# A change to a kernel

A Trainium2 kernel in Tile. Each change is traced through the code before it is run; then its result is given, and at the end why.

## The inputs

From the reference program:

~~~python
D_MODEL = 2048
BATCH = 1
SEQ = 256
DEPTH = 1
HEAD_DIM = 128
ATTN_WIDTH = D_MODEL // 2
N_ATTN_HEADS = ATTN_WIDTH // HEAD_DIM
CONV_WIDTH = D_MODEL - ATTN_WIDTH
CONV_K = 3
IN_WIDTH = 3 * ATTN_WIDTH + 3 * CONV_WIDTH
D_FF = ((8 * D_MODEL // 3 + 255) // 256) * 256
N_MOD = 9
Q_BLOCK = 128
FFN_RES = 0.5
EPS = 1e-6
kernel_name = "hymba_stickbreak_shortconv_macaron_adaln"
_drawn_inputs = setup_inputs
def setup_inputs(seed: int = 0) -> dict:
    key = jax.random.key(seed)
    ks = jax.random.split(key, 13)
    f32 = jnp.float32
    def nrm(k, shape, scale):
        return jax.random.normal(k, shape, f32) * scale
    return {
        "x": nrm(ks[0], (BATCH, SEQ, D_MODEL), 1.0),
        "c": nrm(ks[1], (BATCH, D_MODEL), 1.0),
        "w_ada": nrm(ks[2], (DEPTH, D_MODEL, N_MOD * D_MODEL), 0.5 * D_MODEL ** -0.5),
        "b_ada": nrm(ks[3], (DEPTH, N_MOD * D_MODEL), 0.02),
        "w1_gu": nrm(ks[4], (DEPTH, D_MODEL, 2 * D_FF), D_MODEL ** -0.5),
        "w1_down": nrm(ks[5], (DEPTH, D_FF, D_MODEL), D_FF ** -0.5),
        "w_in": nrm(ks[6], (DEPTH, D_MODEL, IN_WIDTH), D_MODEL ** -0.5),
        "q_norm_w": 1.0 + nrm(ks[7], (DEPTH, HEAD_DIM), 0.02),
        "k_norm_w": 1.0 + nrm(ks[8], (DEPTH, HEAD_DIM), 0.02),
        "conv_w": nrm(ks[9], (DEPTH, CONV_K, CONV_WIDTH), CONV_K ** -0.5),
        "w_out": nrm(ks[10], (DEPTH, D_MODEL, D_MODEL), D_MODEL ** -0.5),
        "w2_gu": nrm(ks[11], (DEPTH, D_MODEL, 2 * D_FF), D_MODEL ** -0.5),
        "w2_down": nrm(ks[12], (DEPTH, D_FF, D_MODEL), D_FF ** -0.5),
    }
def setup_inputs(seed=0):
    import zlib
    import numpy as np
    out = dict(_drawn_inputs(seed))
    spreads = {}
    factors = {'q_norm_w': 28.813, 'k_norm_w': 25.244}
    for name, (base, spread) in spreads.items():
        noise = np.random.default_rng([zlib.crc32(name.encode()), seed]).standard_normal(out[name].shape)
        drawn = base * np.exp(spread * noise) if base else spread * noise
        out[name] = __import__('jax').numpy.asarray(drawn.astype(out[name].dtype))
    for name, factor in factors.items():
        out[name] = (out[name] * factor).astype(out[name].dtype)
    return out
~~~

## The kernel

This version passes the check below.

~~~python
import math
from collections import deque
from contextlib import ExitStack
import concourse.bass as bass
import concourse.tile as tile
from concourse import mybir
from concourse._compat import with_exitstack
from concourse.masks import make_identity
F32 = mybir.dt.float32
F32R = mybir.dt.float32r
AF = mybir.ActivationFunctionType
ALU = mybir.AluOpType
AX = mybir.AxisListType
P = 128
T = 256
D = 2048
KD = D // P
FF = 5632
H = 8
HD = 128
AW = 1024
EPS = 1e-6
NEG = -1.0e30
NRAW = 5
AHEAD = 4
NT2 = 6
W0, W1, W2, W3, W4 = 1.0, 0.5, 1.0, 1.0, 0.0
CUT = -1
GO = 6
ATT0 = 4
QP = 4
ST = 2
DB, DQ, DS, DL, DT = 1, 1, 0, 0, 0
OUT = 3
LAG = 0
CB = 2
CW = CB * P
PE_KS = (3, 7, 11)
KEEP = 2
LAST = (0, 1, 4, 5, 2, 3, 6, 7, 10, 8, 9)
SET_A = (0, 1, 2, 3, 10)
SET_B = (4, 5, 6, 7, 8, 9)
GROUPS = ((0, 6), (6, 11))
class Kern:
    def __init__(self, ctx, tc, x, c, w_ada, b_ada, w1_gu, w1_down, w_in, q_norm_w, k_norm_w,
                 conv_w, w_out, w2_gu, w2_down, out):
        self.tc, self.nc = tc, tc.nc
        self.x, self.c, self.out = x[0], c, out[0]
        self.w_ada, self.b_ada = w_ada[0], b_ada
        self.w1_gu, self.w1_down, self.w2_gu, self.w2_down = w1_gu[0], w1_down[0], w2_gu[0], w2_down[0]
        self.w_in, self.w_out = w_in[0], w_out[0]
        self.qn_w, self.kn_w, self.conv_w = q_norm_w, k_norm_w, conv_w[0]
        pool = lambda name, bufs, **kw: ctx.enter_context(tc.tile_pool(name=name, bufs=bufs, **kw))
        self.const = pool("const", 1)
        self.big = pool("big", 6)
        self.rawp = pool("rawp", NRAW)
        self.hip = pool("hip", AHEAD + 1)
        self.lop = pool("lop", AHEAD + 1)
        self.adap = pool("adap", 1)
        self.ev = pool("ev", 2)
        self.t2 = pool("t2", NT2)
        self.small = pool("small", 2)
        self.psA = pool("psA", 6, space=bass.MemoryType.PSUM)
        self.psM = pool("psM", 2, space=bass.MemoryType.PSUM)
        self.n = 0
        self.later = deque()
        self.soft = deque()
        self.have = set()
    def nm(self, s):
        self.n += 1
        return f"{s}_{self.n}"
    def tmp(self):
        return self.t2.tile([P, 520], F32, tag="t2", name=self.nm("t2"))
    def misc(self):
        return self.psM.tile([P, 512], F32, tag="m", name=self.nm("m"))
    def acc(self):
        return [self.psA.tile([P, 512], F32, tag="acc", name=self.nm("acc")) for _ in range(2)]
    def bigt(self, dt=F32R):
        return self.big.tile([P, 4, 2, T], dt, tag="big", name=self.nm("big"))
    def tiny(self, w=8, tag="tiny"):
        return self.small.tile([P, w], F32, tag=f"{tag}{w}", name=self.nm(tag))
    def constants(self):
        nc = self.nc
        self.ident = self.const.tile([P, P], F32, name="ident")
        make_identity(nc, self.ident)
        self.ones = self.const.tile([P, P], F32, name="ones")
        nc.vector.memset(self.ones, 1.0)
        self.epsb = self.const.tile([P, 1], F32, name="epsb")
        nc.vector.memset(self.epsb, EPS)
        self.later_keys = self.const.tile([P, P], F32, name="later_keys")
        nc.gpsimd.memset(self.later_keys, 1.0)
        nc.gpsimd.affine_select(out=self.later_keys, in_=self.later_keys, compare_op=ALU.is_gt, fill=0.0,
                                base=0, pattern=[[-1, P]], channel_multiplier=1)
        self.causal = self.const.tile([P, 384], F32, name="causal")
        nc.gpsimd.memset(self.causal, 0.0)
        for o in (0, 256):
            nc.gpsimd.affine_select(out=self.causal[:, o:o + P], in_=self.causal[:, o:o + P], compare_op=ALU.is_gt,
                                    fill=NEG, base=0, pattern=[[1, P]], channel_multiplier=-1)
        self.quad = self.const.tile([P, P], F32, name="quad")
        nc.vector.tensor_add(self.quad[:, 0:32], self.ident[:, 0:32], self.ident[:, 32:64])
        for q in (2, 3):
            nc.vector.tensor_add(self.quad[:, 0:32], self.quad[:, 0:32], self.ident[:, 32 * q:32 * q + 32])
        for q in (1, 2, 3):
            nc.vector.tensor_copy(self.quad[:, 32 * q:32 * q + 32], self.quad[:, 0:32])
    def vectors(self):
        nc = self.nc
        crow = self.tmp()
        nc.scalar.dma_start(crow[0:16, 0:P], self.c.rearrange("o (j p) -> (o j) p", p=P))
        self.load_x()
        nc.scalar.preload_act_table(AF.Silu)
        ps = self.misc()
        nc.tensor.transpose(ps[:, 0:16], crow[0:16, 0:P], self.ident[0:16, 0:16])
        self.cact = self.const.tile([P, 16], F32, name="cact")
        nc.scalar.activation(self.cact, ps[:, 0:16], AF.Silu)
        rows = self.tmp()
        b = self.b_ada.rearrange("o (j p) -> (o j) p", p=P)
        self.row_loads = [(rows[:, 0:P], b[0:P]), (rows[0:16, P:2 * P], b[P:144]),
                          (rows[16:40, P:2 * P], self.conv_w.rearrange("k (j p) -> (k j) p", p=P)),
                          (rows[40:41, P:2 * P], self.qn_w), (rows[41:42, P:2 * P], self.kn_w)]
        self.rows = rows
        vec = self.const.tile([P, 170], F32, name="vec")
        self.b_lo, self.b_hi = vec[:, 42:170], vec[:, 0:16]
        self.convw = vec[:, 16:40].rearrange("p (k j) -> p k j", j=8)
        self.qw, self.kw = vec[:, 40:41], vec[:, 41:42]
        self.kws = self.const.tile([P, 1], F32, name="kws")
        self.vec = vec
        self.mod = self.const.tile([P, 144], F32, name="mod")
    def more_vectors(self):
        nc, rows, vec = self.nc, self.rows, self.vec
        ps = self.misc()
        nc.tensor.transpose(ps[:, 0:42], rows[0:42, P:2 * P], self.ident[0:42, 0:42])
        nc.tensor.transpose(ps[:, P:2 * P], rows[:, 0:P], self.ident)
        nc.scalar.copy(vec[:, 42:170], ps[:, P:2 * P])
        nc.scalar.copy(vec[:, 0:42], ps[:, 0:42])
        nc.scalar.mul(self.kws, self.kw, 1.0 / math.sqrt(HD))
    def ada_step(self, acc, w, k):
        nc = self.nc
        if k == 0:
            nc.vector.tensor_scalar_mul(acc, w, self.cact[:, 0:1])
        else:
            nc.vector.scalar_tensor_tensor(acc, w, self.cact[:, k:k + 1], acc, op0=ALU.mult, op1=ALU.add)
    def ada_half(self, sec, half):
        st = {}
        nc = self.nc
        def alloc():
            return self.adap.tile([P, 1024], F32, tag="ada", name=self.nm("ada"))
        def done(acc):
            st["val"] = self.small.tile([P, 32], F32, tag="val", name=self.nm("val"))
            def fold(q):
                tr = self.tmp()
                nc.vector.transpose(tr[:, 0:512], acc[:, 512 * q:512 * (q + 1)])
                nc.vector.reduce_sum(st["val"][:, 16 * q:16 * (q + 1)],
                                     tr[:, 0:512].rearrange("p (b e) -> p b e", e=32), axis=AX.X)
                if q == 1:
                    self.at(QP, pe)
                    self.at(QP + 1, finish)
            return [lambda: fold(0), lambda: fold(1)]
        def pe():
            st["ps"] = self.misc()
            nc.tensor.matmul(st["ps"][:, 0:32], self.quad, st["val"], start=True, stop=True)
        def finish():
            ps = st["ps"][:, 0:32].rearrange("p (j q) -> p q j", q=4)
            cs = slice(16 * sec + 8 * half, 16 * sec + 8 * half + 8)
            o, b = self.mod[:, cs], (self.b_lo[:, cs] if sec < 8 else self.b_hi[:, 8 * half:8 * half + 8])
            for q in range(4):
                r = slice(32 * q, 32 * q + 32)
                nc.vector.tensor_add(o[r], ps[r, q, :], b[r])
            self.ada_post(o, ("", "scale", "" if sec == 5 else "half")[sec % 3])
            self.have.add((sec, half))
        def make(r):
            def fn(raw):
                raw = raw.rearrange("p a b -> p (a b)").rearrange("p (a b) -> p a b", a=2)
                if r == 0:
                    st["acc"] = alloc()
                for a in range(2):
                    self.soft.append(lambda a=a: self.ada_step(st["acc"], raw[:, a, :], 2 * r + a))
                if r == 7:
                    self.soft.extend(done(st["acc"]))
            return fn
        c0 = sec * D + 1024 * half
        def parts(r):
            return lambda raw: [(raw.rearrange("p a b -> p (a b)").rearrange("p (a b) -> p a b", a=2),
                                 self.w_ada[256 * r:256 * (r + 1), c0:c0 + 1024].rearrange("(k p) c -> p k c", p=P))]
        return [dict(kind="ada", fn=make(r), parts=parts(r)) for r in range(8)]
    def ada_chunk(self, ch):
        nc = self.nc
        st = {}
        direct = PE_KS if ch == 0 else ()
        def on_pe(w, one, first, last):
            for j in range(4):
                nc.tensor.matmul(st["ps"][:, j:j + 1], w[:, j * P:(j + 1) * P], one, start=first and j == 0,
                                 stop=last and j == 3, skip_group_check=True)
        def make(r):
            def fn(raw):
                if r == 0:
                    if ch == 0:
                        self.ada_acc = self.adap.tile([P, 2, 512], F32, tag="ada", name=self.nm("ada"))
                    st["acc"] = self.ada_acc[:, ch % 2, :]
                for a in range(4):
                    k = 4 * r + a
                    if k not in direct:
                        self.soft.append(lambda a=a, k=k: self.ada_step(st["acc"], raw[:, a, :], k))
                for k in range(4 * r, 4 * r + 4):
                    if k in direct:
                        if k == direct[0]:
                            st["ps"] = self.misc()
                        on_pe(raw[:, k % 4, :], self.cact[:, k:k + 1], k == direct[0], False)
            return fn
        def parts(r):
            return lambda raw: [(raw[:, :, CW * s:CW * (s + 1)],
                                 self.w_ada[512 * r:512 * (r + 1), D * s + CW * ch:D * s + CW * (ch + 1)].rearrange("(k p) c -> p k c", p=P))
                                for s in range(2)] + (self.row_loads if ch == 0 and r == 0 else [])
        ents = [dict(kind="ada", fn=make(r), now=True, parts=parts(r)) for r in range(4)]
        def end():
            while self.soft:
                self.soft.popleft()()
            if not direct:
                st["ps"] = self.misc()
            on_pe(st["acc"], self.ones[:, 0:1], not direct, True)
            a, b = CB * ch, CB * ch + CB
            nc.vector.scalar_tensor_tensor(self.mod[:, 16 + a:16 + b], st["ps"][:, CB:2 * CB], 1.0, self.b_lo[:, 16 + a:16 + b],
                                           op0=ALU.add, op1=ALU.add)
            nc.vector.tensor_add(self.mod[:, a:b], st["ps"][:, 0:CB], self.b_lo[:, a:b])
            self.shifted(a, self.scaled(a))
        return ents, end
    def want(self, sec, half):
        while (sec, half) not in self.have and (self.soft or self.later):
            self.ease(len(self.soft))
            self.flush()
        assert (sec, half) in self.have, (sec, half)
    def ada_post(self, o, post):
        nc = self.nc
        if post == "scale":
            nc.vector.tensor_scalar_add(o, o, 1.0)
        elif post == "half":
            nc.vector.tensor_scalar_mul(o, o, 0.5)
    def weights(self, w, r0, c0, cons):
        return dict(kind="w", ap=w[r0:r0 + 512, c0:c0 + 512].rearrange("(k p) c -> p k c", p=P), cons=cons)
    def at(self, delay, fn):
        self.later.append([delay, fn])
    def flush(self):
        while self.later:
            first = min(e[0] for e in self.later)
            due = [e for e in self.later if e[0] == first]
            self.later = deque(e for e in self.later if e[0] > first)
            for e in due:
                e[1]()
    def ease(self, n):
        for _ in range(min(len(self.soft), max(1, n))):
            self.soft.popleft()()
    def tick(self):
        due = [e for e in self.later if e[0] <= 0]
        self.later = deque(e for e in self.later if e[0] > 0)
        for e in self.later:
            e[0] -= 1
        for e in due:
            e[1]()
    def run(self, entries):
        nc = self.nc
        pend = deque()
        raws = deque()
        loads = [e for e in entries if e["kind"] != "call"]
        issued = done = 0
        def issue():
            nonlocal issued
            while issued < min(len(loads), done + NRAW):
                raw = self.rawp.tile([P, 4, 512], F32, tag="raw", name=self.nm("raw"))
                e = loads[issued]
                for part, ap in e["parts"](raw) if "parts" in e else [(raw, e["ap"])]:
                    nc.sync.dma_start(part, ap)
                raws.append(raw)
                issued += 1
        def consume():
            cons, h, hi, lo = pend.popleft()
            cons(h, hi, lo)
            self.tick()
        issue()
        for e in entries:
            if e["kind"] == "call":
                while len(pend) > e.get("keep", len(pend)):
                    consume()
                e["fn"]()
                continue
            issue()
            raw = raws.popleft()
            done += 1
            if e["kind"] == "ada":
                e["fn"](raw)
                if e.get("now"):
                    while len(self.soft) > LAG:
                        self.soft.popleft()()
                continue
            def high(h, raw=raw):
                hi = self.hip.tile([P, 2, 512], F32R, tag="hi", name=self.nm("hi"))
                nc.scalar.copy(hi, raw[:, 2 * h:2 * h + 2, :])
                return hi
            def prepare(h, e=e, raw=raw, hi=None):
                hi = hi or high(h)
                lo = self.lop.tile([P, 2, 512], F32R, tag="lo", name=self.nm("lo"))
                nc.vector.tensor_sub(lo, raw[:, 2 * h:2 * h + 2, :], hi.bitcast(F32))
                pend.append((e["cons"], h, hi, lo))
            if "between" in e:
                his = [high(h) for h in range(2)]
                e["between"]()
                for h in range(2):
                    prepare(h, hi=his[h])
                continue
            if e.get("fresh"):
                self.high, self.prepare = high, prepare
                while pend and pend[0][0] is not e["cons"]:
                    consume()
                self.norm_rest()
                continue
            for h in range(2):
                prepare(h)
                self.ease(len(self.soft) - 8)
                if len(pend) > AHEAD:
                    consume()
                self.ease(1)
        while pend:
            consume()
        self.flush()
    def mm_T(self, accs, hi, lo, rhs, first, last, pairs=(0, 1)):
        nc = self.nc
        for pr in pairs:
            for i in range(2):
                for kk in range(2):
                    cs = slice((2 * pr + i) * P, (2 * pr + i + 1) * P)
                    o = accs[pr][i]
                    nc.tensor.matmul(o, hi[:, kk, cs], rhs[kk].rearrange("p a t -> p (a t)"),
                                     start=first and kk == 0, stop=False)
                    nc.tensor.matmul(o[:, 0:T], lo[:, kk, cs], rhs[kk][:, 0, :],
                                     start=False, stop=last and kk == 1)
    def mm_D(self, acc, hi, lo, rhs, first, last, i):
        nc = self.nc
        cs = slice((2 + i) * P, (3 + i) * P)
        o = acc[i][:, 0:T]
        for kk in range(2):
            nc.tensor.matmul(o, hi[:, kk, cs], rhs[kk][:, 0, :], start=first and kk == 0, stop=False)
            nc.tensor.matmul(o, hi[:, kk, cs], rhs[kk][:, 1, :], start=False, stop=False)
            nc.tensor.matmul(o, lo[:, kk, cs], rhs[kk][:, 0, :], start=False, stop=last and kk == 1)
    def group_T(self, w, rows, c0, rhs_of, finish, finish_one=None):
        state = {}
        out = []
        nu = len(rows)
        def make(u):
            def cons(h, hi, lo):
                first, last = u == 0 and h == 0, u == nu - 1 and h == 1
                rhs = [rhs_of(4 * u + 2 * h + kk) for kk in range(2)]
                if first:
                    state["accs"] = [self.acc(), self.acc()]
                accs = state["accs"]
                if u < nu - 1 and finish_one:
                    self.mm_T(accs, hi, lo, rhs, first, False, (0,))
                    for i in range(2):
                        self.mm_D(accs[1], hi, lo, rhs, first, False, i)
                elif u < nu - 1:
                    self.mm_T(accs, hi, lo, rhs, first, False)
                elif h == 0:
                    self.mm_T(accs, hi, lo, rhs, first, False, (0,))
                    state["held"] = (accs, hi, lo, rhs, first, False, (1,))
                else:
                    self.mm_T(accs, hi, lo, rhs, False, True, (0,))
                    finish(0, accs[0])
                    if finish_one:
                        for i in range(2):
                            self.mm_D(accs[1], *state["held"][1:-1], i)
                            self.mm_D(accs[1], hi, lo, rhs, False, True, i)
                        for i in range(2):
                            finish_one(i, accs[1][i][:, 0:T])
                    else:
                        self.mm_T(*state["held"])
                        self.mm_T(accs, hi, lo, rhs, False, True, (1,))
                        finish(1, accs[1])
            return cons
        for u in range(nu):
            out.append(self.weights(w, rows[u], c0, make(u)))
        return out
    def evacuate(self, acc):
        c = self.ev.tile([P, 2, 512], F32, tag="ev", name=self.nm("ev"))
        for i in range(2):
            self.nc.scalar.copy(c[:, i, :], acc[i])
        return c
    def half_sum(self, acc, out):
        c = self.evacuate(acc)
        self.nc.vector.tensor_add(out, c[:, :, 0:T], c[:, :, T:2 * T])
    def split(self, dst, src):
        nc = self.nc
        nc.scalar.copy(dst[:, :, 0, :], src)
        nc.vector.tensor_sub(dst[:, :, 1, :], src, dst[:, :, 0, :].bitcast(F32))
    def mm_N(self, acc, hi, lo, h, first, last):
        nc = self.nc
        for tt in range(2):
            ts = slice(tt * P, (tt + 1) * P)
            for kk in range(2):
                nc.tensor.matmul(acc[tt], h[kk][:, 0, ts], hi[:, kk, :], start=first and kk == 0, stop=False, skip_group_check=True)
                nc.tensor.matmul(acc[tt], h[kk][:, 0, ts], lo[:, kk, :], start=False, stop=False, skip_group_check=True)
                nc.tensor.matmul(acc[tt], h[kk][:, 1, ts], hi[:, kk, :], start=False, stop=last and kk == 1,
                                 skip_group_check=True)
    def flip_split(self, dst, src):
        nc = self.nc
        for pr in range(2):
            ps = self.misc()
            for i in range(2):
                for tt in range(2):
                    nc.tensor.transpose(ps[:, i * T + tt * P:i * T + (tt + 1) * P],
                                        src[tt][:, (2 * pr + i) * P:(2 * pr + i + 1) * P], self.ident)
            self.split(dst[:, 2 * pr:2 * pr + 2], ps.rearrange("p (i t) -> p i t", i=2))
    def rsqrt(self, y, v, x, scale, t):
        nc = self.nc
        nc.scalar.activation(y, x, AF.Ln, bias=self.epsb, scale=scale)
        nc.scalar.activation(y, y, AF.Exp, scale=-0.5)
        def rest():
            nc.vector.tensor_scalar(v, x, scale, EPS, op0=ALU.mult, op1=ALU.add)
            nc.vector.tensor_mul(t, y, y)
            nc.vector.scalar_tensor_tensor(t, t, -0.5, v, op0=ALU.mult, op1=ALU.mult)
            nc.vector.scalar_tensor_tensor(y, t, 1.5, y, op0=ALU.add, op1=ALU.mult)
        return rest
    def table(self):
        self.nc.scalar.preload_act_table_set("natural_log_exp_and_others")
    def norm_end(self, sec):
        self.rrow = self.ssq
        self.hS = self.const.tile([P, KD, 2, T], F32R, tag="hS", name=self.nm("hS"))
        self.h_done, self.h_sec = 0, sec
        nc = self.nc
        s, y = self.tmp(), self.rrow
        v, t = s[:, 0:T], s[:, T:2 * T]
        nc.scalar.activation(y, self.ss[:, 0:T], AF.Ln, bias=self.epsb, scale=1.0 / D)
        nc.scalar.activation(y, y, AF.Exp, scale=-0.5)
        nc.scalar.activation(t, y, AF.Square)
        def norm_rest():
            for u in (sec, sec + 1):
                self.want(u, 0)
            nc.vector.tensor_scalar(v, self.ss[:, 0:T], 1.0 / D, EPS, op0=ALU.mult, op1=ALU.add)
            xn = self.tmp()[:, 0:512].rearrange("p (i t) -> p i t", i=2)
            sc = self.mod[:, 16 * (sec + 1):16 * (sec + 1) + 2]
            nc.vector.scalar_tensor_tensor(xn[:, 0, :], self.xT[:, 0, :], sc[:, 0:1], y, op0=ALU.mult, op1=ALU.mult)
            nc.vector.scalar_tensor_tensor(t, t, -0.5, v, op0=ALU.mult, op1=ALU.mult)
            nc.vector.scalar_tensor_tensor(xn[:, 0, :], t, 1.5, xn[:, 0, :], op0=ALU.add, op1=ALU.mult)
            nc.vector.scalar_tensor_tensor(y, t, 1.5, y, op0=ALU.add, op1=ALU.mult)
            nc.vector.scalar_tensor_tensor(xn[:, 1, :], self.xT[:, 1, :], sc[:, 1:2], y, op0=ALU.mult, op1=ALU.mult)
            self.shifted(0, xn)
            self.h_done = 2
            self.prepare(1)
            self.need_h(4)
        self.norm_rest = norm_rest
    def scaled(self, k):
        nc = self.nc
        xn = self.tmp()[:, 0:512].rearrange("p (i t) -> p i t", i=2)
        for i in range(2):
            sc = self.mod[:, 16 * (self.h_sec + 1) + k + i:16 * (self.h_sec + 1) + k + i + 1]
            nc.vector.scalar_tensor_tensor(xn[:, i, :], self.xT[:, k + i, :], sc, self.rrow, op0=ALU.mult, op1=ALU.mult)
        return xn
    def shifted(self, k, xn):
        nc = self.nc
        for i in range(2):
            sh = self.mod[:, 16 * self.h_sec + k + i:16 * self.h_sec + k + i + 1]
            nc.scalar.activation(self.hS[:, k + i, 0, :], xn[:, i, :], AF.Identity, bias=sh)
        for i in range(2):
            sh = self.mod[:, 16 * self.h_sec + k + i:16 * self.h_sec + k + i + 1]
            nc.vector.scalar_tensor_tensor(self.hS[:, k + i, 1, :], xn[:, i, :], sh, self.hS[:, k + i, 0, :].bitcast(F32),
                                           op0=ALU.add, op1=ALU.subtract)
    def need_h(self, upto):
        while self.h_sec and self.h_done < min(upto, KD):
            for sec in (self.h_sec, self.h_sec + 1):
                self.want(sec, self.h_done // 8)
            self.shifted(self.h_done, self.scaled(self.h_done))
            self.h_done += 2
    def load_x(self):
        nc = self.nc
        self.xT = self.const.tile([P, KD, T], F32, name="xT")
        xs = []
        for tt in range(2):
            xt = self.bigt(F32).rearrange("p a b t -> p (a b t)")
            nc.sync.dma_start(xt, self.x[tt * P:(tt + 1) * P, :])
            xs.append(xt)
        self.xs = xs
    def first_norm(self):
        nc = self.nc
        self.table()
        self.ssx = self.tiny(4, "ssx")
        sq = self.bigt(F32).rearrange("p a b t -> p (a b t)")
        for i in range(4):
            part = sq[:, 1024 * (i % 2):1024 * (i % 2 + 1)]
            nc.scalar.activation(part, self.xs[i // 2][:, 1024 * (i % 2):1024 * (i % 2 + 1)], AF.Square)
            nc.vector.reduce_sum(self.ssx[:, i:i + 1], part, axis=AX.X)
        def flip(ks, tiles):
            for tt in range(2):
                for k, ps in zip(ks, tiles):
                    for i in range(2):
                        nc.tensor.transpose(ps[:, i * T + tt * P:i * T + (tt + 1) * P],
                                            self.xs[tt][:, (k + i) * P:(k + i + 1) * P], self.ident)
            for k, ps in zip(ks, tiles):
                nc.scalar.copy(self.xT[:, k:k + 2, :], ps.rearrange("p (i t) -> p i t", i=2))
        flip(range(0, 12, 2), self.acc() + self.acc() + self.acc())
        flip(range(12, 16, 2), self.acc())
        self.hS = self.const.tile([P, KD, 2, T], F32R, tag="hS", name=self.nm("hS"))
        self.h_sec = 0
    def first_rows(self):
        nc = self.nc
        r, t = self.tiny(2, "nr"), self.tiny(6, "nt")
        pairs = self.ssx.rearrange("p (t i) -> p t i", i=2)
        nc.vector.tensor_add(t[:, 4:6], pairs[:, :, 0], pairs[:, :, 1])
        rest = self.rsqrt(r, t[:, 0:2], t[:, 4:6], 1.0 / D, t[:, 2:4])
        def rows():
            rest()
            self.rrow = self.const.tile([P, T], F32, tag="ssq", name="rrow")
            dg = self.tmp()
            ps = self.misc()
            for tt in range(2):
                nc.vector.tensor_scalar_mul(dg[:, tt * P:(tt + 1) * P], self.ident, r[:, tt:tt + 1])
            nc.tensor.matmul(ps[:, 0:T], self.ones, dg[:, 0:T], start=True, stop=True)
            nc.scalar.copy(self.rrow, ps[:, 0:T])
        return rows
    def residual(self, d0, acc, gate):
        c = self.evacuate(acc)
        for h in range(2):
            for i in range(2):
                self.residual_one(d0 + i, c[:, i, h * T:(h + 1) * T], gate)
    def residual_one(self, d, src, gate):
        self.want(gate, d // 8)
        xd = self.xT[:, d, :]
        self.nc.vector.scalar_tensor_tensor(xd, src, self.mod[:, 16 * gate + d:16 * gate + d + 1], xd, op0=ALU.mult, op1=ALU.add)
    def after_residual(self, d0):
        nc = self.nc
        if d0 == 0:
            self.ssq = self.const.tile([P, T], F32, tag="ssq", name=self.nm("ssq"))
            self.table()
        sq = self.tmp()[:, 0:512].rearrange("p (i t) -> p i t", i=2)
        ssq = self.ssq
        def square():
            nc.scalar.activation(sq, self.xT[:, d0:d0 + 2, :], AF.Square)
            if d0 < KD - 4:
                self.at(0, add)
        def add():
            if d0 == 0:
                nc.vector.tensor_add(ssq, sq[:, 0, :], sq[:, 1, :])
            else:
                for i in range(2):
                    nc.vector.tensor_add(ssq, ssq, sq[:, i, :])
        if d0 == KD - 4:
            self.sq = sq
            self.hi0 = self.high(0)
        self.at(DQ, square)
    def after_last(self, i, next_sec):
        nc = self.nc
        if i == 0:
            self.flush()
            self.ss = self.misc()
            nc.tensor.matmul(self.ss[:, 0:T], self.ones, self.ssq, start=True, stop=False)
            for j in range(2):
                nc.tensor.matmul(self.ss[:, 0:T], self.ones, self.sq[:, j, :], start=False, stop=False)
            self.sq = self.tmp()[:, 0:512].rearrange("p (i t) -> p i t", i=2)
        nc.scalar.activation(self.sq[:, i, :], self.xT[:, KD - 2 + i, :], AF.Square)
        nc.tensor.matmul(self.ss[:, 0:T], self.ones, self.sq[:, i, :], start=False, stop=i == 1)
        if i == 1:
            self.prepare(0, hi=self.hi0)
            self.norm_end(next_sec)
    def ffn(self, w_gu, w_down, gate, done, done_last, first):
        nc = self.nc
        rows = [512 * u for u in range(4)]
        act, sil = {}, {}
        def fin_gate(cg):
            def fin(acc):
                sil[cg] = [self.tmp()[:, 0:512] for _ in range(2)]
                for tt in range(2):
                    nc.scalar.activation(sil[cg][tt], acc[tt], AF.Silu)
            return fin
        def fin_up(cg):
            def fin(acc):
                act[cg] = self.bigt()
                for tt in range(2):
                    nc.vector.tensor_mul(sil[cg][tt], acc[tt], sil[cg][tt])
                self.at(ST, lambda: self.flip_split(act[cg], sil[cg]))
            return fin
        rhs = lambda k: self.hS[:, k]
        def col(n):
            return (FF if n % 2 else 0) + 512 * (n // 2)
        def wide_fin(n):
            return (fin_up if n % 2 else fin_gate)(n // 2)
        out = [[], [], [], []]
        if first:
            nfull = len(SET_A) + len(SET_B)
            wins = self.windows(w_gu, col, lambda n: wide_fin(n))
            out[0], out[3] = wins[:-1], wins[-1]
        else:
            nfull = 3
            cols = [self.group_N(w_gu, col(n), wide_fin(n), n == 0) for n in range(nfull)]
            out[3] = [cols[n][u] for u in range(4) for n in range(nfull)]
        for gi, (a, b) in enumerate(GROUPS):
            gu, down = [], []
            for cg in range(a, b):
                if 2 * cg >= nfull:
                    gu += self.group_N(w_gu, 512 * cg, fin_gate(cg))
                if 2 * cg + 1 >= nfull:
                    gu += self.group_N(w_gu, FF + 512 * cg, fin_up(cg))
            for dg in range(4):
                last = gi == len(GROUPS) - 1
                def fin(pr, acc, dg=dg, last=last):
                    d0 = 4 * dg + 2 * pr
                    self.residual(d0, acc, gate)
                    if last:
                        done(d0)
                def fin_one(i, src):
                    self.residual_one(KD - 2 + i, src, gate)
                    done_last(i)
                down += self.group_T(w_down, [512 * cg for cg in range(a, b)], 512 * dg,
                                     lambda k, a=a: act[a + k // 4][:, k % 4], fin, fin_one if last and dg == 3 else None)
            out += [gu, down]
        return out
    def windows(self, w, col, fin_of):
        nc = self.nc
        order = [n for n in LAST if n]
        kept = {}
        visits = []
        last_win = KD // CB - 1
        st = {}
        def slot(n):
            i = order.index(n)
            return st["slots"][i // 2][:, i % 2]
        def begin():
            st["slots"] = [self.bigt(F32).rearrange("p a b t -> p (a b t)").rearrange("p (m a c) -> p m a c", m=2, a=2)
                           for _ in range((len(order) + 1) // 2)]
            st["home"] = self.acc()
            st["free"] = deque([self.acc(), self.acc()])
            for i in range(2):
                open_(i)
        def open_(i):
            if i >= len(visits):
                return
            n, k0, _ = visits[i]
            st["acc", i] = st["free"].popleft()
            if k0:
                for pr in range(2):
                    nc.scalar.copy(st["acc", i][pr], slot(n)[:, pr, :])
        def visit(n, k0, k1):
            i = None
            if n:
                i = len(visits)
                visits.append((n, k0, k1))
            def half(k, hi, lo):
                if "home" not in st:
                    begin()
                if i is None:
                    acc = st["home"]
                else:
                    acc = st["acc", i]
                self.mm_N(acc, hi, lo, [self.hS[:, k + kk] for kk in range(2)], k == 0, k + 2 == k1)
                if k + 2 == k1:
                    if k1 == KD:
                        fin_of(n)(acc)
                    elif n:
                        for pr in range(2):
                            nc.scalar.copy(slot(n)[:, pr, :], acc[pr])
                    if n or k1 == KD:
                        st["free"].append(acc)
                    if n:
                        open_(i + 2)
            return half
        def four(n, k0):
            half = visit(n, k0, k0 + 4)
            return dict(kind="w", ap=w[P * k0:P * (k0 + 4), col(n):col(n) + 512].rearrange("(k p) c -> p k c", p=P),
                        cons=lambda h, hi, lo: half(k0 + 2 * h, hi, lo))
        def two(ns, k0):
            halves = [visit(n, k0, k0 + 2) for n in ns]
            return dict(kind="w", parts=lambda raw: [(raw[:, 2 * i:2 * i + 2, :],
                                                      w[P * k0:P * (k0 + 2), col(n):col(n) + 512].rearrange("(k p) c -> p k c", p=P))
                                                     for i, n in enumerate(ns)],
                        cons=lambda h, hi, lo: halves[h](k0, hi, lo))
        pairs = [SET_B[i:i + 2] for i in range(0, len(SET_B), 2)]
        wins = []
        for i in range(last_win):
            if i == 0:
                wins.append([two(p, 0) for p in pairs])
            elif i % 2:
                wins.append([four(n, 2 * i - 2) for n in SET_A])
            else:
                wins.append([four(n, 2 * i - 2) for n in SET_B])
        final = []
        for n in LAST:
            if n in SET_A:
                final.append(four(n, KD - 4))
            elif n % 2 == 0:
                final.append(two((n, n + 1), KD - 2))
        wins.append(final)
        return wins
    def store(self, d0):
        nc = self.nc
        def go():
            o = self.tmp()[:, 0:512].rearrange("p (tt c) -> p tt c", tt=2)
            for tt in range(2):
                ps = self.misc()
                for i in range(2):
                    nc.tensor.transpose(ps[:, i * P:(i + 1) * P], self.xT[:, d0 + i, tt * P:(tt + 1) * P], self.ident)
                if tt == 0:
                    nc.scalar.copy(o[:, tt, :], ps[:, 0:T])
                else:
                    nc.vector.tensor_copy(o[:, tt, :], ps[:, 0:T])
            nc.sync.dma_start(self.out[:, d0 * P:(d0 + 2) * P].rearrange("(tt p) c -> p tt c", p=P), o)
        if d0 == KD - 2:
            self.flush()
            go()
        else:
            self.at(OUT + d0 // 2 % 2, go)
    def group_N(self, w, c0, finish, wide=False):
        state = {}
        def make(u):
            def cons(h, hi, lo):
                first, last = u == 0 and h == 0, u == 3 and h == 1
                if wide:
                    self.need_h(4 * u + 6 + 2 * h)
                if first:
                    state["acc"] = self.acc()
                self.mm_N(state["acc"], hi, lo, [self.hS[:, 4 * u + 2 * h + kk] for kk in range(2)], first, last)
                if last:
                    finish(state["acc"])
            return cons
        return [self.weights(w, 512 * u, c0, make(u)) for u in range(4)]
    def mixer(self):
        nc = self.nc
        self.hooks = deque()
        st = {"mix": {}}
        def heads(dst, gain, hg):
            def finish(acc):
                if hg == 0 and dst == "q":
                    st["q"], st["k"], st["v"], st["att"] = (self.bigt(F32).rearrange("p a b t -> p (a b) t") for _ in range(4))
                ss, v, t8 = self.tiny(8, "hss"), self.tiny(8, "hv"), self.tiny(8, "ht")
                r = self.tiny(8, "hr")
                for tt in range(2):
                    sq = self.tmp()
                    nc.scalar.activation(sq[:, 0:512], acc[tt], AF.Square)
                    nc.vector.reduce_sum(ss[:, 4 * tt:4 * tt + 4], sq[:, 0:512].rearrange("p (h d) -> p h d", d=HD), axis=AX.X)
                qn = []
                def scale():
                    for tt in range(2):
                        t = self.tmp()[:, 0:512].rearrange("p (h d) -> p h d", d=HD)
                        for i in range(4):
                            nc.scalar.activation(t[:, i, :], acc[tt][:, i * HD:(i + 1) * HD], AF.Copy,
                                                 scale=r[:, 4 * tt + i:4 * tt + i + 1])
                        qn.append(t)
                def go():
                    for hp, ps in enumerate(self.acc()):
                        for i in range(2):
                            for tt in range(2):
                                nc.tensor.transpose(ps[:, i * T + tt * P:i * T + (tt + 1) * P], qn[tt][:, 2 * hp + i, :], self.ident)
                        nc.scalar.activation(st[dst][:, 4 * hg + 2 * hp:4 * hg + 2 * hp + 2, :],
                                             ps.rearrange("p (i t) -> p i t", i=2), AF.Copy, scale=gain)
                self.at(0, lambda: self.rsqrt(r, v, ss, 1.0 / HD, t8)())
                self.at(1, scale)
                self.at(GO, go)
            return finish
        def values(hg):
            def finish(acc):
                v = st["v"].rearrange("p a t -> p (a t)").rearrange("p (tt c) -> p tt c", tt=2)
                for tt in range(2):
                    nc.scalar.copy(v[:, tt, 512 * hg:512 * (hg + 1)], acc[tt])
                if hg == 0:
                    st["vv"] = v
                self.attention(st, list(range(4 * hg, 4 * hg + 4)))
            return finish
        def conv(j):
            cst = {}
            def fin_c(pr, acc):
                t = self.tmp()
                cst["c", pr] = t[:, 0:512].rearrange("p (i t) -> p i t", i=2)
                self.half_sum(acc, cst["c", pr])
            def fin_u(pr, acc):
                s = self.tmp()
                s3 = s[:, 0:512].rearrange("p (i t) -> p i t", i=2)
                self.half_sum(acc, s3)
                g = self.tmp()[:, 0:516].rearrange("p (i t) -> p i t", i=2)
                nc.vector.memset(g[:, :, 0:2], 0.0)
                nc.vector.tensor_mul(g[:, :, 2:258], s3, cst["c", pr])
                y = self.tmp()[:, 0:512].rearrange("p (i t) -> p i t", i=2)
                for i in range(2):
                    b = 4 * j + 2 * pr + i
                    nc.vector.tensor_scalar_mul(y[:, i, :], g[:, i, 0:T], self.convw[:, 0, b:b + 1])
                    for k in (1, 2):
                        nc.vector.scalar_tensor_tensor(y[:, i, :], g[:, i, k:k + T], self.convw[:, k, b:b + 1], y[:, i, :],
                                                       op0=ALU.mult, op1=ALU.add)
                cst["y", pr] = y
            def fin_b(pr, acc):
                if pr == 0:
                    st["mix"][2 + j] = self.bigt()
                s = self.tmp()
                s3 = s[:, 0:512].rearrange("p (i t) -> p i t", i=2)
                self.half_sum(acc, s3)
                nc.vector.tensor_mul(s3, s3, cst["y", pr])
                self.at(DB, lambda: self.split(st["mix"][2 + j][:, 2 * pr:2 * pr + 2], s3))
            rows = [512 * u for u in range(4)]
            rhs = lambda k: self.hS[:, k]
            c = 512 * j
            return (self.group_T(self.w_in, rows, 4 * AW + c, rhs, fin_c)
                    + self.group_T(self.w_in, rows, 5 * AW + c, rhs, fin_u)
                    + self.group_T(self.w_in, rows, 3 * AW + c, rhs, fin_b))
        first = [self.group_N(self.w_in, c, f, c == 0) for c, f in
                 ((0, heads("q", self.qw, 0)), (AW, heads("k", self.kws, 0)), (2 * AW, values(0)))]
        ents = [e for u in range(4) for e in (first[0][u], first[1][u], first[2][u])]
        ents += self.group_N(self.w_in, 512, heads("q", self.qw, 1))
        ents += self.group_N(self.w_in, AW + 512, heads("k", self.kws, 1))
        ents += self.group_N(self.w_in, 2 * AW + 512, values(1))
        for j in range(2):
            ents += conv(j)
        for dg in range(4):
            def fin(pr, acc, dg=dg):
                d0 = 4 * dg + 2 * pr
                self.residual(d0, acc, 5)
                self.after_residual(d0)
            def fin_one(i, src):
                self.residual_one(KD - 2 + i, src, 5)
                self.after_last(i, 6)
            ents += self.group_T(self.w_out, [512 * m for m in range(4)], 512 * dg,
                                 lambda k: st["mix"][k // 4][:, k % 4], fin, fin_one if dg == 3 else None)
        return ents
    def attention(self, st, heads):
        nc = self.nc
        S = {}
        def scores(h):
            ps = self.misc()
            q, k = st["q"][:, h, :], st["k"][:, h, :]
            nc.tensor.matmul(ps[:, 0:T], k[:, 0:P], q, start=True, stop=True)
            nc.tensor.matmul(ps[:, T:384], k[:, P:T], q[:, P:T], start=True, stop=True)
            att = st["att"].rearrange("p a t -> p (a t)")
            z, sp = (att[:, 384 * i:384 * (i + 1)] for i in (h % 3, 3 + h % 2))
            e = self.tmp()[:, 0:384]
            nc.vector.tensor_add(z, ps[:, 0:384], self.causal)
            S[h] = (z, sp)
            def exps():
                nc.scalar.activation(e, z, AF.Abs)
                nc.scalar.activation(e, e, AF.Exp, scale=-1.0)
                nc.scalar.activation(e, e, AF.Ln, bias=1.0)
                self.at(DL, logs)
            def logs():
                nc.vector.scalar_tensor_tensor(sp, z, 0.0, e, op0=ALU.max, op1=ALU.add)
                nc.vector.scalar_tensor_tensor(z, z, 0.0, e, op0=ALU.min, op1=ALU.subtract)
            self.at(DS, exps)
        def tail(h):
            z, sp = S[h]
            ps = self.misc()
            nc.tensor.matmul(ps[:, 0:384], self.later_keys, sp, start=True, stop=False)
            nc.tensor.matmul(ps[:, P:T], self.ones, sp[:, T:384], start=False, stop=True)
            nc.vector.tensor_sub(z, z, ps[:, 0:384])
            self.at(DT, lambda: nc.scalar.activation(z, z, AF.Exp))
        def values(h):
            a, _ = S[h]
            ps = self.misc()
            v = st["vv"]
            nc.tensor.matmul(ps[:, 0:T], v[:, 0, h * HD:(h + 1) * HD], a[:, 0:T], start=True, stop=False)
            nc.tensor.matmul(ps[:, P:T], v[:, 1, h * HD:(h + 1) * HD], a[:, T:384], start=False, stop=True)
            m = h // 4
            if m not in st["mix"]:
                st["mix"][m] = self.bigt()
            dst = st["mix"][m][:, h % 4]
            nc.scalar.copy(dst[:, 0, :], ps[:, 0:T])
            nc.vector.tensor_sub(dst[:, 1, :], ps[:, 0:T], dst[:, 0, :].bitcast(F32))
        order = ((scores, 0), (scores, 1), (tail, 0), (scores, 2), (tail, 1), (values, 0), (scores, 3), (tail, 2),
                 (values, 1), (tail, 3), (values, 2), (values, 3))
        for n, (stage, i) in enumerate(order):
            self.at(ATT0 + 8 * n // 5, lambda stage=stage, h=heads[i]: stage(h))
def spread(main, extra, weights):
    w = [x for n, x in weights for _ in range(n)]
    total, seen, out, e = sum(w), 0.0, [], 0
    for i, m in enumerate(main):
        seen += w[i] if i < len(w) else 0
        out.append(m)
        while e < len(extra) and (e + 0.5) * total <= seen * len(extra):
            out.append(extra[e])
            e += 1
    assert e == len(extra)
    return out
def mix_in(main, extra):
    n, m = len(main), len(extra)
    at = sorted([((2 * i + 1) / (2 * n), 0, i) for i in range(n)] + [((2 * i + 1) / (2 * m), 1, i) for i in range(m)])
    return [(main, extra)[w][i] for _, w, i in at]
def start(k, wins):
    def call(fn, **kw):
        return dict(kind="call", fn=fn, **kw)
    chunks = [k.ada_chunk(ch) for ch in range(KD // CB)]
    c0 = chunks[0][0]
    wins[0][0]["between"] = chunks[0][1]
    st = {}
    ents = ([call(k.more_vectors), c0[0], call(lambda: st.update(rows=k.first_rows())), c0[1], call(lambda: st["rows"]())]
            + c0[2:] + [wins[0][0]])
    for i, win in enumerate(wins):
        ents += mix_in(win[1:] if i == 0 else win, chunks[i + 1][0]) + [call(chunks[i + 1][1], keep=KEEP)]
    return ents
@with_exitstack
def build(ctx: ExitStack, tc: tile.TileContext, *args):
    ctx.enter_context(tc.manual_schedule())
    k = Kern(ctx, tc, *args)
    k.constants()
    k.vectors()
    k.first_norm()
    f1 = k.ffn(k.w1_gu, k.w1_down, 2, k.after_residual, lambda i: k.after_last(i, 3), True)
    mix = k.mixer()
    f2 = k.ffn(k.w2_gu, k.w2_down, 8, k.store, lambda i: k.store(KD - 2) if i else None, False)
    ents = start(k, f1[0])
    def ada(*parts):
        return [e for sec, half in parts for e in k.ada_half(sec, half)]
    tail = len(f1[3])
    main = [e for part in f1[3:] + [mix] + f2[3:] for e in part]
    n = sum(len(part) for part in f1[3:])
    cut = n + len(mix) + CUT
    main[n]["fresh"] = main[n + len(mix)]["fresh"] = True
    ents += spread(main[:cut], ada((2, 0), (2, 1), (3, 0), (4, 0), (3, 1), (4, 1), (5, 0), (5, 1), (6, 0), (7, 0), (6, 1), (7, 1)),
                   ((tail, W0), (n - tail, 1.0), (12, W1), (36, W2), (16 + CUT, W3)))
    ents += spread(main[cut:], ada((8, 0), (8, 1)), ((12, W4), (36, 1.0)))
    k.run(ents)
_INS = ["x", "c", "w_ada", "b_ada", "w1_gu", "w1_down", "w_in", "q_norm_w", "k_norm_w", "conv_w", "w_out",
        "w2_gu", "w2_down"]
_OUTS = [((1, T, D), "float32")]
def kernel(**inputs):
    import numpy as _np
    import concourse.bacc as _bacc
    import concourse.tile as _tile
    from concourse import mybir as _mybir
    from concourse.bass_utils import run_bass_kernel_spmd as _run
    nc = _bacc.Bacc("TRN2", target_bir_lowering=False, num_devices=1)
    arrays, args = {}, []
    for name in _INS:
        a = _np.ascontiguousarray(inputs[name])
        arrays[f"in_{name}_dram"] = a
        args.append(nc.dram_tensor(f"in_{name}_dram", a.shape, _mybir.dt.from_np(a.dtype), kind="ExternalInput").ap())
    for i, (shape, dtype) in enumerate(_OUTS):
        dt = _mybir.dt.from_np(_np.dtype(dtype))
        args.append(nc.dram_tensor(f"out_{i}_dram", shape, dt, kind="ExternalOutput").ap())
    with _tile.TileContext(nc) as tc:
        build(tc, *args)
    r = _run(nc, [arrays], core_ids=[0])
    got = tuple(r.results[0][f"out_{i}_dram"] for i in range(len(_OUTS)))
    return got[0]
~~~

## The check

Each version is built for the chip and then run in the instruction-level simulator with its race detector on. The run must end, and the outputs must be finite and agree with the reference within bounds. A version can fail by a data race, a semaphore race, a deadlock, NaN or inf, wrong values, a read of memory that it has not written, or a refusal by the build. The simulator fills memory that was never written with NaN and refuses most reads of bytes that still belong to an earlier tile. Tile gives a tile its slot at its first write; tiles of one tag take their slots in the order in which the code first writes them, while other ready work may be reordered; a deadlock over slots is found when the kernel is built.

## Change 1, to the kernel above

~~~diff
--- before.py
+++ after.py
@@ -29,7 +29,7 @@
 GO = 6
 ATT0 = 4
 QP = 4
-ST = 2
+SX, SA = 2, 7
 DB, DQ, DS, DL, DT = 1, 1, 0, 0, 0
 OUT = 3
 LAG = 0
@@ -560,18 +560,35 @@
         nc = self.nc
         rows = [512 * u for u in range(4)]
         act, sil = {}, {}
+        def by_quad(src):
+            return src.rearrange("p (k c j) -> p c k j", k=4, c=4)
+        def quads(t):
+            return t.rearrange("p (c k j) -> p c k j", k=4, c=4)
         def fin_gate(cg):
             def fin(acc):
                 sil[cg] = [self.tmp()[:, 0:512] for _ in range(2)]
                 for tt in range(2):
-                    nc.scalar.activation(sil[cg][tt], acc[tt], AF.Silu)
+                    nc.scalar.activation(quads(sil[cg][tt]), by_quad(acc[tt]), AF.Silu)
             return fin
         def fin_up(cg):
             def fin(acc):
-                act[cg] = self.bigt()
+                tr, ex = (self.ev.tile([P, 2, 512], F32, tag="ev", name=self.nm("ev")) for _ in range(2))
                 for tt in range(2):
-                    nc.vector.tensor_mul(sil[cg][tt], acc[tt], sil[cg][tt])
-                self.at(ST, lambda: self.flip_split(act[cg], sil[cg]))
+                    nc.vector.tensor_mul(quads(sil[cg][tt]), by_quad(acc[tt]), quads(sil[cg][tt]))
+                    nc.vector.transpose(tr[:, tt, :], sil[cg][tt])
+                def exchange():
+                    for a in range(4):
+                        for c in range(4):
+                            nc.sync.dma_start(ex[32 * c:32 * c + 32, :, P * a:P * (a + 1)],
+                                              tr[32 * a:32 * a + 32, :, P * c:P * (c + 1)])
+                def parts():
+                    act[cg] = self.bigt()
+                    src = ex.rearrange("p tt (a k j) -> p k (tt a) j", a=4, k=4)
+                    hi, lo = (act[cg][:, :, i, :].rearrange("p k (ta j) -> p k ta j", j=32) for i in range(2))
+                    nc.scalar.copy(hi, src)
+                    nc.vector.tensor_sub(lo, src, hi.bitcast(F32))
+                self.at(SX, exchange)
+                self.at(SA, parts)
             return fin
         rhs = lambda k: self.hS[:, k]
         def col(n):
~~~

### Trace

1. Hunks in order.
 - Constants: `ST = 2` becomes `SX, SA = 2, 7`. These are tick delays used only in `ffn`.
 - `ffn` gains the helpers `by_quad` and `quads`, which are views of a 512-wide tile.
 - `fin_gate`: Silu reads PSUM `acc[tt]` through `by_quad` and writes the `t2` tile through `quads`.
 - `fin_up`: makes two tiles `tr, ex` of pool `ev`, tag `ev`, shape [128, 2, 512] F32. It multiplies in the permuted order and transposes each half on VectorE into `tr`.
 - `exchange`, at delay 2: sixteen DMAs on the sync queue from `tr` to `ex`.
 - `parts`, at delay 7: takes a `big` tile, copies hi on ScalarE and subtracts lo on VectorE. The `flip_split` call, with its `psM` tiles and TensorE transposes, leaves `ffn`.

2. Name `ST`: is it still read anywhere? Its only reader was `self.at(ST, ...)` in `fin_up`, which is removed. `SX` and `SA` are bound at module level. `st` and `S` elsewhere are different names. Nothing dangles.

3. Do the indices put the right element in the right place?
 - `by_quad` takes column f = 128k + 32c + j to (c, k, j), and `quads` stores it at 128c + 32k + j. So `sil[tt]` at token 32a+s, column 128c+32k+r holds f = 128k+32c+r.
 - The VectorE transpose works on 32×32 blocks, each in place. So `tr[32a+r, tt, 128c+32k+s]` holds token 32a+s, f = 128k+32c+r.
 - The DMA for (a, c) copies partitions 32a..32a+31, columns 128c.., to partitions 32c..32c+31, columns 128a... So `ex[32c+r, tt, 128a+32k+s]` has partition 32c+r = f mod 128. For a=0, c=0 the block stays put; for a=1, c=2, rows 32..63 and columns 256..383 go to rows 64..95 and columns 128..255; for a=3, c=3, rows 96..127 stay put.
 - `src` maps (a k j) to (k, tt a, j). The destination time index is 32·(4tt+a)+j = 128tt+32a+j, the token. Slot k holds f block k. This is the layout `mm_T` reads as `act[...][:, k % 4]`.
 Values would be right.

4. Operand legality.
 - The multiply has one PSUM input (`by_quad(acc[tt])`) and one SBUF input, which respects the PSUM page's limit of one PSUM tensor input per VectorE instruction.
 - Its in-place output has the same view as its SBUF input, so no element is overwritten early.
 - Views have at most three free dimensions, with the partition in dim 0, and `tr`/`ex` views step partitions only in dim 0.
 - (tt a) merges, as the tt stride 512 is 4 × 128.
 - The DMA endpoints are both SBUF, F32 to F32, with no cast, so the sync queue is allowed.
 - The VectorE transpose has the same form as the one in `fold`.
 No refusal is seen.

5. Slots of tag `ev`. The pool is `self.ev = pool("ev", 2)`: two slots. Each `fin_up` needs one for `tr` and one for `ex`, and they overlap, because the exchange reads one while it writes the other. With a single group in flight, two slots are exactly enough. Question: can a second group's `tr` be written between `tr` and `ex` of the first?
 A slot goes to a tile at its first write. `tr` is first written by `nc.vector.transpose(tr[:, tt, :], ...)` inside `fin`; `ex` is first written by the first DMA in `exchange`, delayed by `self.at(SX, exchange)`. So the creation order in the generator expression does not matter; the ticks do.

6. Count ticks in the final window of the first FFN. `LAST = (0, 1, 4, 5, 2, 3, 6, 7, 10, 8, 9)` gives the entries four(0), four(1), two(4,5), four(2), four(3), two(6,7), four(10), two(8,9). Each entry is two halves, and `consume` runs `cons` and then one `tick`. Number the consumes from four(0):
 - 1, 2: n=0. At 2, `k + 2 == KD`, so `fin_gate(0)`.
 - 3, 4: n=1. At 4, `fin_up(0)` writes tr0 and queues exchange0 with delay 2. The tick of 4 lowers it to 1.
 - 5: first half of two(4,5), that is n=4 with k0 = 14, k1 = 16: `fin_gate(2)`. The tick lowers the delay to 0.
 - 6: second half, n=5: `fin_up(2)` runs inside `cons` and writes tr2. Only then does the tick find delay 0 due and run exchange0.
 So the first writes come in the order tr0, tr2, ex0, ex2.

7. Could something run exchange0 earlier? `flush` is called from `want`, `after_last`, `store` and the end of `run`. In this window `windows.half` calls `mm_N`, `fin_of`, copies and `open_`; none calls `want`. The `ada` entries mixed in by `spread` append to `soft` and `continue` without a tick. `ease` runs `soft` entries: `ada_step` and `fold`, and `fold` only queues more delayed work. So consumes 4, 5 and 6 stand as counted.
 Could an extra tick fall between 4 and 6? `tick` is called only in `consume`, once per half. None.

8. Follow the slots. tr0 takes one slot and tr2 takes the other, assuming earlier `ev` use is none: `evacuate` first occurs in the down products, after this window. At exchange0 the first DMA writes `ex[0:32, :, 0:128]`, so ex0 needs a slot.
 - tr0 frees its slot only after all its accessors, which include the sixteen DMAs of exchange0, the first of which is this very instruction.
 - tr2 frees its slot after exchange2, whose DMAs write ex2, whose first write comes after ex0's in the tag's order.
 Neither release can happen before ex0 has a slot. This is a cycle on every schedule: reordering other ready work cannot help, because the order of first writes within the tag is fixed.

9. Remaining places, briefly. n=7 follows n=3 by two ticks (consumes 10 and 12), the same collision again. In the grouped sections, gate and up of one group span sixteen halves, so there exchange and parts finish well before the next `fin_up`. `parts` takes its `big` slot later than before, but it is still among the six slots after the window tiles are released as they are visited; this is not reached. The sync queue would also hold weight loads behind the stuck DMA, which adds no new cause.

10. Weighing. The index map and operand rules close. The certain fault is the two-slot `ev` tag, asked for tr0, tr2 and ex0 at once, with ex0's writer being the reader that must release tr0. Slot allocation happens when the kernel is built, so this should be met before any simulated instruction. The forecast is a deadlock over slots found by the build.

Verdict before the run: it deadlocks (chance of passing: 4 in 100).

### Result

The version deadlocked.

~~~text
DeadlockException: Deadlock detected!
Tile ev_292_2044 (needed by I-2104, InstDMACopy from kernel.py::582) is waiting for a slot of tag 'ev' of pool 'ev' (bufs=2); all of that tag's slots are held by ev_291_2043, ev_301_2096.
If the tiles on a line above must be live at the same time, raise bufs= for their tag or give some of them another tag.
  line 944, in kernel: with _tile.TileContext(nc) as tc:
~~~

## Trying a fix

Steps 6 and 8 found it: ev_292 is ex0, held off by ev_291 (tr0) and ev_301 (tr2) in the two slots of 'ev'. A repair that keeps `tr` and `ex` in the two slots of 'ev' must put both exchange and parts before the next fin_up, two ticks on, so SA changes as well as SX.

~~~diff
--- before.py
+++ after.py
@@ -30,5 +30,5 @@
 ATT0 = 4
 QP = 4
-SX, SA = 2, 7
+SX, SA = 0, 1
 DB, DQ, DS, DL, DT = 1, 1, 0, 0, 0
 OUT = 3
~~~

Exchange0 now runs in the tick of consume 4 and parts0 in that of 5, before tr2 at 6; the pair from 10 to 12 closes alike. Every reused `ev` slot then waits only on earlier code. `act[0]` takes the sixth `big` slot and later ones take window tiles already read. No space is added. The remaining risk is a fault in `parts` or the DMA views that the deadlock hid. Chance of passing: 88 in 100.

The patched version passed the check.

The run confirms that 0 and 1 remove the deadlock and that nothing it hid fails the check; it was not run on a chip. The patch cures the fault for the check. It leaves no half of work between `fin_up` and `exchange`, and one in place of five between `exchange` and `parts`. The try's "must put both exchange and parts before the next fin_up" is too strong for `parts`: it is enough that `parts` precedes the next `exchange`. No other place needs mending.

## Why change 1 failed

The rule, from the code and the check's slot rule: a tag must not need a new slot at a first write when each slot held is released only by that instruction itself or by one that cannot run before it. `self.ev = pool("ev", 2)` leaves room for one `tr` and one `ex`. In the earlier kernel `ev` served only `evacuate`, whose tile is written and read without a second tile of the tag to complete it.

On a chip. The build stops while the instructions are being ordered, so no program exists and nothing reaches a chip.

The trace in hindsight. Steps 6 and 8 decided it, and both hold. Step 9's sixteen halves is too wide: with `nfull` = 11, group 5 of the first FFN adds only its up product, 8 halves after half 16, and with `nfull` = 3, group 1 of the second FFN follows group 0's up product by 10. Both gaps still exceed `SA` = 7, the first by only one half, so the conclusion holds.

The index map of step 3 and the operand forms of step 4 stand unchanged in the patched version, so the check accepts both. The repeat at halves 10 and 12 is the same fault, and the same two delays close it.

To carry over. When a change draws two tiles of one tag and delays the first write of the second, lay out first writes in tick order across neighbouring groups. Check that at each first write a slot is free, or is released by work that waits neither for that write nor for a first write of the tag that comes after it.
